# A change to a kernel

A Trainium2 kernel in raw Bass. Each change is traced through the code before it is run; then its result is given, and at the end why.

## The inputs

From the reference program:

~~~python
D_MODEL = 1024
BATCH = 1
SEQ = 256
DEPTH = 2
ATTN_WIDTH = D_MODEL // 2
HEAD_DIM = 64
N_ATTN_HEADS = ATTN_WIDTH // HEAD_DIM
DILATED_PATTERNS = ((128, 1), (512, 4), (2048, 16))
REL_BUCKETS = 32
REL_MAX_DISTANCE = 1024
SSM_WIDTH = D_MODEL - ATTN_WIDTH
SSM_GROUP = 16
SSM_GROUPS = SSM_WIDTH // SSM_GROUP
SSM_STATE = 64
STEP_MIN = 1e-3
STEP_MAX = 1e-1
PEER_HEADS = 8
PEER_KEYS = 128
PEER_EXPERTS = PEER_KEYS * PEER_KEYS
PEER_QUERY_DIM = 128
PEER_TOPK = 16
PEER_CHUNK = 128
EPS = 1e-6
NEG_INF = -1e30
kernel_name = "hybrid_dilated_attn_s5_peer_encoder"
_drawn_inputs = setup_inputs
def setup_inputs(seed: int = 0) -> dict:
    key = jax.random.key(seed)
    ks = jax.random.split(key, 24)
    f32 = jnp.float32
    def nrm(k, shape, scale):
        return jax.random.normal(k, shape, f32) * scale
    mix_in = 3 * ATTN_WIDTH + SSM_WIDTH
    ssm_shape = (DEPTH, 2, SSM_GROUPS, SSM_STATE)
    return {
        "x": nrm(ks[0], (BATCH, SEQ, D_MODEL), 1.0),
        "w_in": nrm(ks[1], (DEPTH, D_MODEL, mix_in), D_MODEL ** -0.5),
        "w_out": nrm(ks[2], (DEPTH, D_MODEL, D_MODEL), D_MODEL ** -0.5),
        "rel_bias": nrm(ks[3], (REL_BUCKETS, N_ATTN_HEADS), 0.5),
        "g_attn": 1.0 + nrm(ks[4], (DEPTH, ATTN_WIDTH), 0.05),
        "g_ssm": 1.0 + nrm(ks[5], (DEPTH, SSM_WIDTH), 0.05),
        "norm_mix": 1.0 + nrm(ks[6], (DEPTH, D_MODEL), 0.05),
        "norm_ffn": 1.0 + nrm(ks[7], (DEPTH, D_MODEL), 0.05),
        "lam_re": -0.5 + nrm(ks[8], ssm_shape, 0.01),
        "lam_im": math.pi * jnp.arange(SSM_STATE, dtype=f32) + nrm(ks[9], ssm_shape, 0.01),
        "log_step": jax.random.uniform(ks[10], (DEPTH, 2, SSM_GROUPS), f32,
                                       minval=math.log(STEP_MIN), maxval=math.log(STEP_MAX)),
        "b_re": nrm(ks[11], (DEPTH, 2, SSM_GROUPS, SSM_STATE, SSM_GROUP), (2 * SSM_GROUP) ** -0.5),
        "b_im": nrm(ks[12], (DEPTH, 2, SSM_GROUPS, SSM_STATE, SSM_GROUP), (2 * SSM_GROUP) ** -0.5),
        "c_re": nrm(ks[13], (DEPTH, 2, SSM_GROUPS, SSM_GROUP, SSM_STATE), (2 * SSM_STATE) ** -0.5),
        "c_im": nrm(ks[14], (DEPTH, 2, SSM_GROUPS, SSM_GROUP, SSM_STATE), (2 * SSM_STATE) ** -0.5),
        "d_skip": nrm(ks[15], (DEPTH, SSM_WIDTH), 1.0),
        "w_glu": nrm(ks[16], (DEPTH, SSM_WIDTH, 2 * SSM_WIDTH), SSM_WIDTH ** -0.5),
        "w_query": nrm(ks[17], (DEPTH, D_MODEL, PEER_HEADS * PEER_QUERY_DIM), D_MODEL ** -0.5),
        "sub_keys": nrm(ks[18], (DEPTH, 2, PEER_HEADS, PEER_KEYS, PEER_QUERY_DIM // 2),
                         (PEER_QUERY_DIM // 2) ** -0.5),
        "expert_u": nrm(ks[19], (DEPTH, PEER_EXPERTS, D_MODEL), D_MODEL ** -0.5),
        "expert_v": nrm(ks[20], (DEPTH, PEER_EXPERTS, D_MODEL), PEER_HEADS ** -0.5),
        "norm_final": 1.0 + nrm(ks[21], (D_MODEL,), 0.05),
    }
def setup_inputs(seed=0):
    import zlib
    import numpy as np
    out = dict(_drawn_inputs(seed))
    spreads = {}
    factors = {}
    for name, (base, spread) in spreads.items():
        noise = np.random.default_rng([zlib.crc32(name.encode()), seed]).standard_normal(out[name].shape)
        drawn = base * np.exp(spread * noise) if base else spread * noise
        out[name] = __import__('jax').numpy.asarray(drawn.astype(out[name].dtype))
    for name, factor in factors.items():
        out[name] = (out[name] * factor).astype(out[name].dtype)
    return out
~~~

## The kernel

This version passes the check below. Parts that the changes do not touch are left out, as marked.

~~~python
import concourse.bass as bass
from concourse import mybir
from contextlib import ExitStack
F32 = mybir.dt.float32
F32R = mybir.dt.float32r
U32 = mybir.dt.uint32
ALU = mybir.AluOpType
ACT = mybir.ActivationFunctionType
AX = mybir.AxisListType
P = 128
D = 1024
S = 256
DEPTH = 2
AW = 512
HD = 64
NH = 8
NQ = 4
DC = D // P
TT = S // P
NT = 8
PAIRS = NT // 2
PH = 8
PK = 128
TOPK = 16
EPS = 1e-6
ROUND = 12582912.0
GRID14 = 768.0
TWO_PI_A = 6.28125
TWO_PI_B = 0.0019353071795864769
INV_TWO_PI = 0.15915494309189535
TWO_PI_BELOW = 6.28318501
HALF_PI = 1.5707963267948966
LOWEST = -3.0e38
NCONST = 3 * P + 32
TOEP = 2 * S
HEAD_UPS = 6
EARLY = HEAD_UPS * PH
AHEAD = 8
HOT = 4
BATCHES = 4
N_BATCH = S // HOT
EARLY_LD = EARLY // 4
U_LD = EARLY // 4 + (PK - EARLY) // 2
GATE_BANKS = 3
FREE_AHEAD = 3
GAP_AHEAD = 10
V_LD = EARLY_LD + (PK - EARLY) // 2
assert HOT * BATCHES * PK == 2 * D
assert EARLY % 8 == 0 and (PK - EARLY) % 8 == 0
def encoder(nc, x, w_in, w_out, w_glu, w_query, keys, expert_u, expert_v, rel_bias, gains,
            norm_final, ssm_par, ssm_b, ssm_c, consts, bucket_rows, out):
    ctx = ExitStack()
    with ctx:
        def sb(name, shape, dt=F32):
            return ctx.enter_context(nc.sbuf_tensor(name, shape, dt))
        def sem(name):
            return ctx.enter_context(nc.semaphore(name))
        cst = sb("cst", [P, NCONST])
        ident, antiident, iota = cst[:, 0:P], cst[:, P:2 * P], cst[:, 2 * P:3 * P]
        steps_ab = cst[:, 3 * P:3 * P + 32]
        iota16 = cst[:, 2 * P:2 * P + TOPK]
        gain = sb("gain", [P, 28])
        g_mix, g_ffn, g_cat, d_skip = gain[:, 0:8], gain[:, 8:16], gain[:, 16:24], gain[:, 24:28]
# ... lines 64 to 89 left out
        def take(words):
            at[0] += words
            assert at[0] <= PK * S
            return arena[:, at[0] - words:at[0]]
# ... lines 94 to 105 left out
        FIRST_READ = -(-at[0] // S)
# ... lines 107 to 145 left out
        def again(words):
            return take(words)
# ... lines 148 to 172 left out
        SCORE_BANK = (2, 4)
        MAG_BANK = 3
        ps = ctx.enter_context(nc.psum_tensor("ps", [P, 8, 512], F32))
        toep_d = nc.dram_tensor("toep_scratch", [NH, TOEP], F32, kind="Internal")
        x_d = nc.dram_tensor("x_scratch", [P, TT * D], F32, kind="Internal")
# ... lines 178 to 207 left out
        s_qk_sb = sem("s_qk_sb")
        s_v_sb = sem("s_v_sb")
        s_turns = sem("s_turns")
        s_tab = sem("s_tab")
# ... lines 212 to 226 left out
        s_pv = sem("s_pv")
# ... lines 228 to 241 left out
        s_qh = sem("s_qh")
        s_sc = sem("s_sc")
        s_sc_sb = sem("s_sc_sb")
        s_sc_used = sem("s_sc_used")
        s_topd = sem("s_topd")
        s_gexp = sem("s_gexp")
        s_sel = sem("s_sel")
        s_seltr = sem("s_seltr")
        s_selT = sem("s_selT")
        s_hhi = sem("s_hhi")
        s_hlo = sem("s_hlo")
        s_hot1 = sem("s_hot1")
        s_hot2 = [sem(f"s_hot2_{i}") for i in range(2)]
        s_gated = sem("s_gated")
        s_hot_free = sem("s_hot_free")
        s_gmul = sem("s_gmul")
        s_gates = sem("s_gates")
        s_u_ld = [sem(f"s_u_ld{i}") for i in range(2)]
        s_v_ld = [sem(f"s_v_ld{i}") for i in range(2)]
        s_vu_ld = [sem(f"s_vu_ld{i}") for i in range(2)]
        s_uv_ld = [sem(f"s_uv_ld{i}") for i in range(2)]
        s_u_hi = sem("s_u_hi")
        s_v_hi = sem("s_v_hi")
        s_u_lo = sem("s_u_lo")
        s_v_lo = sem("s_v_lo")
        s_u_mm = sem("s_u_mm")
        s_v_mm = sem("s_v_mm")
        s_gelu = sem("s_gelu")
        s_wt = sem("s_wt")
        s_xback = sem("s_xback")
        s_gfin = sem("s_gfin")
        s_fin = sem("s_fin")
        s_out = sem("s_out")
        block = ctx.enter_context(nc.Block())
        def col(ap, i, n=1):
            return ap[:, bass.ds(i, n)]
        def over(ap, n):
            return ap.unsqueeze(1).broadcast_to([ap.shape[0], n, ap.shape[1]])
        @block.sync
        def _(sp):
            for a in range(TT):
                sp.dma_start(xs[:, a, :], x[a * P:(a + 1) * P, :]).then_inc(s_xin, 16)
            sp.dma_start(cst[:, :], consts).then_inc(s_const, 16)
            sp.wait_ge(s_relones, 1)
            sp.dma_start(rel_sb[0:32, :], rel_bias).then_inc(s_rel, 16)
            sp.dma_start(rows_sb, bucket_rows).then_inc(s_rel, 16)
            overlap = bass.AP(toep_d, 0, [[1, P], [TOEP, NH], [1, 3 * P]])
            def load_u(l, c, s):
                sp.dma_start(u_raw[s][:, :, :], expert_u[bass.ds(l * PK + c, 1), :, :]
                             .rearrange("o p n -> (o p) n").rearrange("p (k n) -> p k n", k=DC)).then_inc(s_u_ld[s], 16)
            def load_v(l, c, dst, signal):
                sp.dma_start(dst, expert_v[bass.ds(l * PK + c, 1), :, :]
                             .rearrange("o p n -> (o p) n")).then_inc(signal, 16)
            def load_w(it, kind, n, signal):
                sp.dma_start(w_slot[:, kind:kind + n, :, :],
                             w_in[bass.ds(it, 1), :, kind * D:(kind + n) * D].rearrange("o p n -> (o p) n")
                             .rearrange("p (m k n) -> p m k n", m=n, k=DC)).then_inc(signal, 16)
            def load_c(it):
                sp.dma_start(c_raw, ssm_c[bass.ds(it, 1), :, :].rearrange("o p n -> (o p) n")
                             .rearrange("p (n r m) -> p n r m", n=NT, r=2)).then_inc(s_c_ld, 16)
            def load_b(it, half):
                sp.wait_ge(s_bu, NT * it + 4 + 4 * half)
                n = NT * P
                sp.dma_start(b_f[:, half * n:(half + 1) * n],
                             ssm_b[bass.ds(it, 1), :, half * n:(half + 1) * n].rearrange("o p n -> (o p) n"))\
                    .then_inc(s_b_ld[half], 16)
            def first_load(l, part):
                if part == 0:
                    load_w(l * NQ, 3, 1, s_w_u)
                elif part == 1:
                    load_w(l * NQ, 0, 2, s_w_qk)
                elif part == 2:
                    load_w(l * NQ, 2, 1, s_w_v)
                    load_c(l * NQ)
                else:
                    sp.dma_start(gain[:, :], gains[bass.ds(l, 1), :, :].rearrange("o p n -> (o p) n"))\
                        .then_inc(s_gain, 16)
                    sp.wait_ge(s_toep_d, 16)
                    sp.dma_start(bias, overlap).then_inc(s_bias, 16)
            def layer(l, more):
                sp.wait_ge(s_layer, 1 + l)
                sp.dma_start(par, ssm_par[bass.ds(l, 1), :, :, :].rearrange("o p k n -> (o p) k n"))\
                    .then_inc(s_par, 16)
                with sp.Fori(0, NQ - 1) as q:
                    it = l * NQ + q
                    load_b(it, 0)
                    sp.wait_ge(s_proj, 3 * it + 4)
                    load_w(it + 1, 3, 1, s_w_u)
                    load_b(it, 1)
                    sp.wait_ge(s_proj, 3 * it + 5)
                    sp.sem_inc(s_w_free, 1)
                    load_w(it + 1, 0, 2, s_w_qk)
                    sp.wait_ge(s_c_tmp, 1 + it + 1)
                    load_c(it + 1)
                    sp.wait_ge(s_proj, 3 * it + 6)
                    load_w(it + 1, 2, 1, s_w_v)
                load_b(l * NQ + NQ - 1, 0)
                load_b(l * NQ + NQ - 1, 1)
                sp.wait_ge(s_proj, 3 + (l + 1) * 3 * NQ)
                sp.dma_start(w_glu_sb, w_glu[bass.ds(l, 1), :, :].rearrange("o p n -> (o p) n")
                             .rearrange("p (k n) -> p k n", k=4)).then_inc(s_wglu, 16)
                sp.wait_ge(s_y, 4 + (l + 1) * NT * NQ)
                sp.dma_start(w_out_sb, w_out[bass.ds(l, 1), :, :].rearrange("o p n -> (o p) n")
                             .rearrange("p (k n) -> p k n", k=DC)).then_inc(s_wout, 16)
                def first_u(k):
                    sp.dma_start(early_raw[k], expert_u[bass.ds(l * PK + k, 1), :, :]
                                 .rearrange("o p n -> (o p) n")).then_inc(s_u_ld[k] if k < 2 else s_uv_ld[k - 2], 16)
                sp.wait_ge(s_ysum, 1 + NQ * (l + 1))
                for k in range(4):
                    first_u(k)
                sp.wait_ge(s_x1, TT * (l + 1))
                sp.dma_start(x_d.ap(), xs_f).then_inc(s_spill, 16)
                def load_head(h, s):
                    ih = l * PH + h
                    sp.dma_start(wq_slot[:, s, :, :], w_query[bass.ds(ih, 1), :, :]
                                 .rearrange("o p n -> (o p) n").rearrange("p (k n) -> p k n", k=DC))\
                        .then_inc(s_wq[s], 16)
                    sp.dma_start(key_slot[:, s, :], keys[bass.ds(ih, 1), :, :]
                                 .rearrange("o p n -> (o p) n")).then_inc(s_wq[s], 16)
                def next_u(c, s):
                    sp.wait_ge(s_u_lo, l * PK + c - 1)
                    load_u(l, c, s)
                def next_v(c, s):
                    sp.wait_ge(s_v_lo, l * PK + c - 1)
                    load_v(l, c, v_raw[s], s_v_ld[s])
                def early_v(c, k):
                    load_v(l, c, early_raw[k], s_vu_ld[k] if k < 2 else s_v_ld[k - 2])
                def early_u(c, k):
                    sp.dma_start(early_raw[k], expert_u[bass.ds(l * PK + c, 1), :, :]
                                 .rearrange("o p n -> (o p) n")).then_inc(s_u_ld[k] if k < 2 else s_uv_ld[k - 2], 16)
                def head_loads(h, s, following, ups):
                    if following:
                        sp.wait_ge(s_sc, 1 + l * PH + h + 1)
                        load_head(h + 2, s)
                    for j in range(ups):
                        c = h * HEAD_UPS + j + 4
                        sp.wait_ge(s_u_lo, l * PK + c - 3)
                        early_u(c, (s * HEAD_UPS + j) % 4)
                for s in range(2):
                    load_head(s, s)
                with sp.Fori(0, PH // 2 - 1) as hp:
                    for s in range(2):
                        head_loads(hp * 2 + s, s, True, HEAD_UPS)
                head_loads(PH - 2, 0, False, HEAD_UPS)
                head_loads(PH - 1, 1, False, HEAD_UPS - 4)
                for c in range(EARLY, EARLY + AHEAD):
                    sp.wait_ge(s_u_lo, l * PK + c - (3 if c < EARLY + 2 else 1))
                    load_u(l, c, c % 2)
                for s in range(2):
                    sp.wait_ge(s_u_lo, l * PK + EARLY + AHEAD - 1 + s)
                    early_v(s, s)
                sp.wait_ge(s_hot_free, 4 + (l + 1) * N_BATCH)
                early_v(2, 2)
                early_v(3, 3)
                with sp.Fori(0, EARLY // 4 - 1) as i:
                    for k in range(4):
                        sp.wait_ge(s_v_lo, l * PK + i * 4 + k + 1)
                        early_v(i * 4 + k + 4, k)
                for s in range(2):
                    sp.wait_ge(s_v_lo, l * PK + EARLY - 3 + s)
                    load_u(l, EARLY + AHEAD + s, s)
                for s in range(2):
                    next_v(EARLY + s, s)
                for j in range(8):
                    next_v(EARLY + j + 2, j % 2)
                    next_u(EARLY + AHEAD + j + 2, j % 2)
                    if j == 0:
                        sp.wait_ge(s_wt, l * PK + FIRST_READ)
                        sp.dma_start(xs_f, x_d.ap()).then_inc(s_xback, 16)
                    elif more and j < 5:
                        first_load(l + 1, j - 1)
                with sp.Fori(0, (PK - EARLY - AHEAD - 10) // 2) as i:
                    for s in range(2):
                        next_v(i * 2 + s + EARLY + 10, s)
                        next_u(i * 2 + s + EARLY + AHEAD + 10, s)
                for c in range(PK - AHEAD, PK):
                    next_v(c, c % 2)
            for part in range(4):
                first_load(0, part)
            with sp.Fori(0, DEPTH - 1) as l:
                layer(l, True)
            layer(DEPTH - 1, False)
            sp.wait_ge(s_layer, 1 + DEPTH)
            sp.dma_start(gfin, norm_final.partition_broadcast(P)).then_inc(s_gfin, 16)
            sp.wait_ge(s_fin, 1)
            sp.dma_start(out.rearrange("(a p) n -> p a n", p=P), xn).then_inc(s_out, 16)
            sp.wait_ge(s_out, 16)
        @block.tensor
        def _(pe):
            pe.wait_ge(s_const, 16)
            pe.wait_ge(s_rel, 32)
            pe.matmul(ps[0:NH, 0, :], rel_sb, rows_sb, start=True, stop=True).then_inc(s_toep_mm, 1)
            AHEAD_BANK = (6, 6, 7, 7, 4, 4, 5, 5)
            AHEAD_HALF = (0, 1, 0, 1, 0, 1, 0, 1)
            def transposes(src, a, sem_done):
                for c in range(DC):
                    m = pe.transpose(ps[:, 2 * a + c // 4, (c % 4) * P:(c % 4 + 1) * P],
                                     src[:, a, c * P:(c + 1) * P], ident)
                    if c % 4 == 3:
                        m.then_inc(sem_done, 1)
            with pe.Fori(0, DEPTH) as l:
                pe.wait_ge(s_toep_sb, 1)
                for a in range(TT):
                    pe.wait_ge(s_xn, 4 * l + a + 1)
                    transposes(xn, a, s_tr)
                def project(q, kind, lo, hi):
                    it = l * NQ + q
                    if lo == 0 and kind == 3:
                        pe.wait_ge(s_w_u, 16 * (it + 1))
                        pe.wait_ge(s_v_sb, 1 + it)
                    if lo == 0 and kind == 0:
                        pe.wait_ge(s_w_qk, 16 * (it + 1))
                        pe.wait_ge(s_qk_sb, 1 + it)
                    if lo == 0 and kind == 2:
                        pe.wait_ge(s_w_v, 16 * (it + 1))
                        pe.wait_ge(s_u_sb, it + 1)
                    if kind == 2:
                        for a in range(lo, hi):
                            for k in range(DC):
                                m = pe.matmul(ps[:, 1, a * P:(a + 1) * P], hT[:, k, a * P:(a + 1) * P],
                                              w_slot[:, 2, k, :], start=(k == 0), stop=(k == DC - 1))
                    else:
                        bank, o = {3: (1, S), 0: (0, 0), 1: (0, S)}[kind]
                        for k in range(lo, hi):
                            m = pe.matmul(ps[:, bank, o:o + S], w_slot[:, kind, k, :], hT[:, k, :],
                                          start=(k == 0), stop=(k == DC - 1))
                    if hi == (TT if kind == 2 else DC) and kind != 0:
                        m.then_inc(s_proj, 1)
                def b_pair(q, p):
                    it, half = l * NQ + q, p // 2
                    if p % 2 == 0:
                        pe.wait_ge(s_b_ld[half], 16 * (it + 1))
                    if p == 0:
                        pe.wait_ge(s_u_sb, it + 1)
                    pe.wait_ge(s_pp, it * NT + 2 * p + 2)
                    for r in range(2):
                        for n in (2 * p, 2 * p + 1):
                            rows = slice(32 * (n % 4), 32 * (n % 4) + 32)
                            m = pe.matmul(ps[:, 5 + n % 2, r * S:(r + 1) * S], b_sb[rows, n, r, :],
                                          u_all[rows, q, n // 4, :], start=True, stop=True)
                            if r:
                                m.then_inc(s_bu, 1)
                def c_pair(q, p):
                    it = l * NQ + q
                    if p == 0:
                        pe.wait_ge(s_ysum, 1 + it)
                        pe.wait_ge(s_c, 1 + it + 1)
                    pe.wait_ge(s_outc, 2 + it * NT + 2 * p + 2)
                    pe.wait_ge(s_outs, 2 + it * NT + 2 * p + 2)
                    for j, (kind, part) in enumerate(((0, 0), (1, 1), (2, 0), (2, 1))):
                        for n in (2 * p, 2 * p + 1):
                            k, o = n % 4, n // 4 * S
                            src = (outc, outs, outs, outc)[j][n % 4]
                            m = pe.matmul(ps[32 * k:32 * k + 32, 7, o:o + S], c_sb[q % 2][:, kind, n, :],
                                          src[:, part, :], start=(j == 0), stop=(j == 3))
                            if j == 3:
                                m.then_inc(s_y, 1)
                def scores(q, head):
                    it = l * NQ + q
                    pe.wait_ge(s_qk_sb, 1 + it + 1)
                    pe.wait_ge(s_attn, 1 + it)
                    for a in range(TT):
                        dst = ps[:, SCORE_BANK[head], a * S:(a + 1) * S]
                        pe.matmul(dst, antiident, bias[:, bass.ds(q * 2 + head, 1), P - a * P:P - a * P + S]
                                  .rearrange("p o n -> p (o n)"), start=True, stop=False)
                        m = pe.matmul(dst, qT[head * HD:(head + 1) * HD, a * P:(a + 1) * P],
                                      kT[head * HD:(head + 1) * HD, :], start=False, stop=True)
                    m.then_inc(s_score, 1)
                def prob_transposes(q, head):
                    it = l * NQ + q
                    pe.wait_ge(s_exp, it * 2 + head + 1)
                    pe.wait_ge(s_pT, 1 + it * 2 + head)
                    for a in range(TT):
                        for b in range(TT):
                            o = a * S + b * P
                            m = pe.transpose(ps[:, SCORE_BANK[head], o:o + P], probs[:, 2 * head + a, b * P:(b + 1) * P],
                                             ident)
                    m.then_inc(s_ptr, 1)
                def values(q, head):
                    it = l * NQ + q
                    pe.wait_ge(s_v_sb, 1 + it + 1)
                    pe.wait_ge(s_pT, 1 + it * 2 + head + 1)
                    for a in range(TT):
                        s = 2 * head + a
                        for b in range(TT):
                            m = pe.matmul(ps[:, 2, s * HD:(s + 1) * HD], pT[:, a, b, :],
                                          v_sb[:, b, head * HD:(head + 1) * HD],
                                          start=(b == 0), stop=(b == TT - 1))
                    if head:
                        m.then_inc(s_pv, 1)
                def attention(q, s, late):
                    if (s, late) == (0, True):
                        if q == 0:
                            pe.wait_ge(s_bias, 16 * (l + 1))
                        scores(q, 0)
                    if (s, late) == (1, False):
                        scores(q, 1)
                    if (s, late) == (2, False):
                        prob_transposes(q, 0)
                    if (s, late) == (2, True):
                        values(q, 0)
                    if (s, late) == (3, False):
                        prob_transposes(q, 1)
                    if (s, late) == (3, True):
                        values(q, 1)
                def projections(q, s, late):
                    for kind, lo, hi in {(0, False): ((3, 0, 4),), (0, True): ((3, 4, 8),), (1, False): ((0, 0, 3),),
                                         (1, True): ((0, 3, 8),), (2, False): ((1, 0, 3),), (2, True): ((1, 3, 8),),
                                         (3, False): ((2, 0, 1),), (3, True): ((2, 1, 2),)}[s, late]:
                        project(q, kind, lo, hi)
                pe.wait_ge(s_hT, (2 * l + 1) * 4)
                project(0, 3, 0, DC)
                project(0, 0, 0, DC)
                b_pair(0, 0)
                project(0, 1, 0, DC)
                project(0, 2, 0, TT)
                b_pair(0, 1)
                for g in range(NQ * PAIRS):
                    q, s = divmod(g, PAIRS)
                    if s:
                        attention(q, s, False)
                    if q + 1 < NQ:
                        projections(q + 1, s, False)
                    if g + 2 < NQ * PAIRS:
                        b_pair((g + 2) // PAIRS, (g + 2) % PAIRS)
                    if g:
                        c_pair((g - 1) // PAIRS, (g - 1) % PAIRS)
                    if q + 1 < NQ:
                        projections(q + 1, s, True)
                    attention(q, s, True)
                c_pair(NQ - 1, PAIRS - 1)
                pe.wait_ge(s_wglu, 16 * (l + 1))
                pe.wait_ge(s_yT, 1 + NQ * (l + 1))
                pe.wait_ge(s_attn, 1 + NQ * (l + 1))
                for a in range(TT):
                    for half in range(2):
                        for k in range(4):
                            m = pe.matmul(ps[:, 2 * a + half, :], yT[:, k, a * P:(a + 1) * P],
                                          w_glu_sb[:, k, half * AW:(half + 1) * AW],
                                          start=(k == 0), stop=(k == 3))
                    m.then_inc(s_glu, 1)
                def w_out_half(a, half):
                    for k in range(DC):
                        m = pe.matmul(ps[:, 4 + 2 * a + half, :], mixT[:, k, a * P:(a + 1) * P],
                                      w_out_sb[:, k, half * 512:(half + 1) * 512],
                                      start=(k == 0), stop=(k == DC - 1))
                    m.then_inc(s_wo, 1)
                pe.wait_ge(s_mixn, 2 * l + 1)
                transposes(mixn, 0, s_mixtr)
                pe.wait_ge(s_mixT, 4 * l + 2)
                pe.wait_ge(s_wout, 16 * (l + 1))
                w_out_half(0, 0)
                pe.wait_ge(s_mixn, 2 * l + 2)
                transposes(mixn, 1, s_mixtr)
                w_out_half(0, 1)
                pe.wait_ge(s_mixT, 4 * l + 4)
                w_out_half(1, 0)
                pe.wait_ge(s_xn, 4 * l + 3)
                transposes(xn, 0, s_tr)
                w_out_half(1, 1)
                pe.wait_ge(s_xn, 4 * l + 4)
                transposes(xn, 1, s_tr)
                def up(c, hl, bank, o):
                    n = l * PK + c
                    pe.wait_ge(s_u_lo, n + 1)
                    terms = ((0, 0), (0, 1), (1, 0))
                    for k in range(DC):
                        for j, (wp, hp_) in enumerate(terms):
                            m = pe.matmul(ps[:, bank, o:o + S], hl[:, wp, k, :], h_hl[:, hp_, k, :],
                                          start=(k == 0 and j == 0), stop=(k == DC - 1 and j == 2))
                    m.then_inc(s_u_mm, 1)
                def up_early(c, k):
                    pe.wait_ge(s_gelu, 2 + l * PK + c - 1)
                    up(c, early_hl[k], 4 + k % 2, 0)
                def up_ahead(c, j, hl):
                    up(c, hl, AHEAD_BANK[j], AHEAD_HALF[j] * S)
                def down(c, s, first=False, last=False):
                    n = l * PK + c
                    pe.wait_ge(s_v_lo, n + 1)
                    pe.wait_ge(s_wt, n + 1)
                    terms = ((0, 0), (0, 1), (1, 0))
                    for a in range(TT):
                        for j, (wp, vp) in enumerate(terms):
                            for half in range(2):
                                m = pe.matmul(ps[:, 2 * a + half, :], w_hl[s][:, wp, a * P:(a + 1) * P],
                                              v_hl[s][:, vp, half * 512:(half + 1) * 512],
                                              start=(first and j == 0), stop=(last and j == 2))
                    m.then_inc(s_v_mm, 1)
                def query(h, s, nth):
                    pe.wait_ge(s_wq[s], 32 * (l * (PH // 2) + nth + 1))
                    for k in range(DC):
                        m = pe.matmul(ps[:, 6, 0:S], wq_slot[:, s, k, :], hT[:, k, :],
                                      start=(k == 0), stop=(k == DC - 1))
                    m.then_inc(s_q, 1)
                def head_scores(h, s):
                    ih = l * PH + h
                    pe.wait_ge(s_qh, ih + 1)
                    pe.wait_ge(s_sc_sb, 1 + ih)
                    for half in range(2):
                        for a in range(TT):
                            m = pe.matmul(ps[:, half, a * PK:(a + 1) * PK],
                                          qh[half * 64:half * 64 + 64, a * P:(a + 1) * P],
                                          key_slot[half * 64:half * 64 + 64, s, :], start=True, stop=True)
                    m.then_inc(s_sc, 1)
                def head(h, s, following, nth):
                    for j in range(HEAD_UPS):
                        up_early(h * HEAD_UPS + j, (s * HEAD_UPS + j) % 4)
                        if following and j == 2:
                            query(h + 1, 1 - s, nth)
                        if following and j == 4:
                            head_scores(h + 1, 1 - s)
                pe.wait_ge(s_hT, (2 * l + 2) * 4)
                query(0, 0, 0)
                pe.wait_ge(s_hlo, TT * (l + 1))
                head_scores(0, 0)
                with pe.Fori(0, PH // 2 - 1) as hp:
                    head(hp * 2, 0, True, hp)
                    head(hp * 2 + 1, 1, True, hp + 1)
                head(PH - 2, 0, True, PH // 2 - 1)
                head(PH - 1, 1, False, 0)
                up_ahead(EARLY, 0, early_hl[0])
                up_ahead(EARLY + 1, 1, early_hl[1])
                pe.wait_ge(s_sel, l + 1)
                for k in range(3):
                    for a in range(TT):
                        m = pe.transpose(ps[:, 2 + k // 2, (k % 2) * S + a * P:(k % 2) * S + (a + 1) * P],
                                         sel[:, k, a, :, :].rearrange("p h j -> p (h j)"), ident)
                m.then_inc(s_seltr, 1)
                up_ahead(EARLY + 2, 2, early_hl[2])
                pe.wait_ge(s_selT, l + 1)
                ahead = FREE_AHEAD
                for t in range(N_BATCH):
                    b, batch = t % BATCHES, l * N_BATCH + t
                    pe.wait_ge(s_gates, batch + 2)
                    pe.wait_ge(s_gated, batch + 1)
                    pe.wait_ge(s_hot2[t % 2], l * (N_BATCH // 2) + t // 2 + 1)
                    for j in range(HOT):
                        m = pe.matmul(ps[:, t % GATE_BANKS, j * P:(j + 1) * P], hot2[t % 3][:, j, :].bitcast(F32),
                                      hot1[b][:, j, :], start=True, stop=True)
                    m.then_inc(s_hot_free, 1)
                    if t % GAP_AHEAD == GAP_AHEAD - 3 and ahead < AHEAD:
                        if ahead == 4:
                            pe.wait_ge(s_gelu, 2 + l * PK + EARLY)
                        up_ahead(EARLY + ahead, ahead, early_hl[ahead % 4])
                        ahead += 1
                assert ahead == AHEAD
                down(0, 0, first=True)
                down(1, 1)
                with pe.Fori(0, EARLY // 2 - 1) as i:
                    for s in range(2):
                        down(i * 2 + s + 2, s)
                with pe.Fori(0, (PK - EARLY) // 8 - 1) as i:
                    for j in range(8):
                        c = i * 8 + j + EARLY
                        down(c, j % 2)
                        if j % 2 == 0:
                            pe.wait_ge(s_gelu, 2 + l * PK + c + 2)
                        up_ahead(c + AHEAD, j, early_hl[j % 2])
                for c in range(PK - AHEAD, PK):
                    down(c, c % 2, last=(c == PK - 1))
        @block.scalar
        def _(act):
            AHEAD_BANK = (6, 6, 7, 7, 4, 4, 5, 5)
            AHEAD_HALF = (0, 1, 0, 1, 0, 1, 0, 1)
            def fenced(func=ACT.Copy):
                act.activation(fence[0:1, 0:1], fence[0:1, 1:2], func)
            def table_of(func):
                act.drain()
                act.activation(fence[0:1, 0:1], fence[0:1, 1:2], func)
            act.wait_ge(s_toep_mm, 1)
            act.activation(toep_sb, ps[0:NH, 0, :], ACT.Copy).then_inc(s_toep_sb, 1)
            act.wait_ge(s_toep_sb, 1)
            act.dma_start(toep_d.ap(), toep_sb).then_inc(s_toep_d, 16)
            act.wait_ge(s_memset, 1)
            def squares(src, n, j, scratch):
                return act.activation(scratch[:, 0:n], src, ACT.Square, accum_out=stat[:, j:j + 1])
            with act.Fori(0, DEPTH) as l:
                table_of(ACT.Sqrt)
                act.wait_ge(s_layer, 1 + l)
                for a in range(TT):
                    act.wait_ge(s_xin, 16 * (a + 1))
                    squares(xs[:, a, :], D, a, turn_f)
                    act.drain()
                    act.activation(stat[:, 2 + a:3 + a], stat[:, a:a + 1], ACT.Sqrt, bias=eps_c,
                                   scale=1.0 / D).then_inc(s_rms, 1)
                act.wait_ge(s_par, 16 * (l + 1))
                act.activation(sm[:, 0, :], par[:, 2, :], ACT.Exp).then_inc(s_p1, 1)
                act.wait_ge(s_p2, l + 1)
                act.activation(sm[:, 3, :], sm[:, 2, :], ACT.Exp)
                act.activation(sm[:, 9, :], sm[:, 7, :], ACT.Sin, scale=TWO_PI_BELOW)
                act.activation(sm[:, 8, :], sm[:, 7, :], ACT.Abs)
                act.drain()
                act.activation(sm[:, 10, :], sm[:, 8, :], ACT.Sin, scale=-TWO_PI_BELOW, bias=half_pi_c)\
                    .then_inc(s_p3, 1)
                def angles(g):
                    tiles = slice(g % PAIRS * 2, g % PAIRS * 2 + 2)
                    act.wait_ge(s_turns, l * NQ * PAIRS + g + 1)
                    act.activation(tab[:, 1, tiles, :], tab[:, 0, tiles, :], ACT.Abs)
                    act.drain()
                    act.activation(tab[:, 0, tiles, :], tab[:, 0, tiles, :], ACT.Sin, scale=TWO_PI_BELOW)
                    act.activation(tab[:, 1, tiles, :], tab[:, 1, tiles, :], ACT.Sin, scale=-TWO_PI_BELOW,
                                   bias=half_pi_c).then_inc(s_tab, 1)
                def copy_u(q):
                    act.drain()
                    act.wait_ge(s_proj, 3 + 3 * (l * NQ + q) + 1)
                    fenced()
                    for r, src in enumerate((ps[:, 1, S:2 * S], ps[:, 1, S:2 * S][:, ::-1])):
                        m = act.activation(u_all[:, q, r, :], src, ACT.Copy)
                    m.then_inc(s_u_sb, 1)
                def copy_qk(q):
                    act.wait_ge(s_proj, 3 + 3 * (l * NQ + q) + 2)
                    act.activation(qT, ps[:, 0, 0:S], ACT.Copy, scale=HD ** -0.5)
                    act.activation(kT, ps[:, 0, S:2 * S], ACT.Copy).then_inc(s_qk_sb, 1)
                def copy_v(q):
                    act.wait_ge(s_proj, 3 + 3 * (l * NQ + q) + 3)
                    act.wait_ge(s_pv, 1 + l * NQ + q)
                    act.activation(v_sb, ps[:, 1, 0:S].rearrange("p (a n) -> p a n", a=TT), ACT.Copy)\
                        .then_inc(s_v_sb, 1)
                def copy_c(q):
                    it = l * NQ + q
                    act.wait_ge(s_c_tmp, 1 + it + 1)
                    if q >= 2:
                        act.wait_ge(s_y, 4 + (it - 1) * NT)
                    act.activation(c_sb[q % 2][:, 0, :, :], c_tmp[:, 0, :, :], ACT.Copy)
                    act.activation(c_sb[q % 2][:, 1, :, :], c_tmp[:, 0, :, :], ACT.Copy, scale=-1.0)
                    act.activation(c_sb[q % 2][:, 2, :, :], c_tmp[:, 2, :, :], ACT.Copy).then_inc(s_c, 1)
                def exps(q, head):
                    act.wait_ge(s_max, (l * NQ + q) * 2 + head + 1)
                    for a in range(TT):
                        s = 2 * head + a
                        m = act.activation(probs[:, s, :], ps[:, SCORE_BANK[head], a * S:(a + 1) * S], ACT.Exp,
                                           bias=stat[:, 8 + s:9 + s], accum_out=stat[:, 12 + s:13 + s])
                    m.then_inc(s_exp, 1)
                def copy_probs(q, head):
                    act.wait_ge(s_ptr, 1 + (l * NQ + q) * 2 + head + 1)
                    act.activation(pT, ps[:, SCORE_BANK[head], :].rearrange("p (s a n) -> p s a n", s=2, a=TT), ACT.Copy)\
                        .then_inc(s_pT, 1)
                def gelu_y(q):
                    act.drain()
                    act.wait_ge(s_ysum, 1 + l * NQ + q + 1)
                    fenced(ACT.Gelu)
                    act.activation(yT[:, q, :], ysum[:, 1, :], ACT.Gelu).then_inc(s_yT, 1)
                copy_u(0)
                copy_qk(0)
                angles(0)
                angles(1)
                copy_v(0)
                angles(2)
                copy_c(0)
                for q in range(NQ):
                    more = q + 1 < NQ
                    angles(q * PAIRS + 3)
                    if q:
                        gelu_y(q - 1)
                    if more:
                        copy_u(q + 1)
                    exps(q, 0)
                    exps(q, 1)
                    if more:
                        angles(q * PAIRS + 4)
                    copy_probs(q, 0)
                    if more:
                        angles(q * PAIRS + 5)
# ... lines 805 to 824 left out
                def high_u(c, s, nth):
                    act.wait_ge(s_u_ld[s], 16 * (l * U_LD + nth + 1))
                    act.wait_ge(s_u_mm, 2 + l * PK + c - 1)
                    act.activation(u_hl[s][:, 0, :, :], u_raw[s][:, :, :], ACT.Copy).then_inc(s_u_hi, 1)
                def high_early(c, k, nth, free=True):
                    if k < 2:
                        act.wait_ge(s_u_ld[k], 16 * (l * U_LD + nth + 1))
                    else:
                        act.wait_ge(s_uv_ld[k - 2], 16 * (l * EARLY_LD + nth + 1))
                    if free:
                        act.wait_ge(s_u_mm, 2 + l * PK + c - 3)
                    act.activation(early_hl[k][:, 0, :, :], early_raw[k].rearrange("p (k n) -> p k n", k=DC),
                                   ACT.Copy).then_inc(s_u_hi, 1)
                def high_ahead(j):
                    act.wait_ge(s_u_ld[j % 2], 16 * (l * U_LD + EARLY_LD + j // 2 + 1))
                    act.wait_ge(s_u_mm, 2 + l * PK + EARLY + j - 3)
                    act.activation(early_hl[j % 4][:, 0, :, :], u_raw[j % 2][:, :, :], ACT.Copy).then_inc(s_u_hi, 1)
# ... lines 842 to 854 left out
                def high_v(c, s, raw, signal, nth):
                    act.wait_ge(signal, 16 * nth)
                    act.wait_ge(s_v_mm, 2 + l * PK + c - 1)
                    act.activation(v_hl[s][:, 0, :], raw, ACT.Copy).then_inc(s_v_hi, 1)
                def gelu_early(c, s):
                    act.drain()
                    act.wait_ge(s_u_mm, 2 + l * PK + c + 1)
                    fenced(ACT.Gelu)
                    act.activation(gates[:, bass.ds(c, 1), :].rearrange("p o t -> p (o t)"), ps[:, 4 + s, 0:S],
                                   ACT.Gelu).then_inc(s_gelu, 1)
                def gelu(c, j):
                    n = l * PK + c
                    if j % 2 == 0:
                        act.wait_ge(s_u_mm, 2 + n + 2)
                    act.wait_ge(s_wt, n - 1)
                    o = AHEAD_HALF[j] * S
                    act.activation(act_w[:, j % 2, :], ps[:, AHEAD_BANK[j], o:o + S], ACT.Gelu).then_inc(s_gelu, 1)
                def copy_q(h):
                    act.wait_ge(s_q, l * PH + h + 1)
                    act.activation(qh, ps[:, 6, 0:S], ACT.Copy).then_inc(s_qh, 1)
                def copy_scores(h):
                    ih = l * PH + h
                    act.wait_ge(s_sc, 1 + ih + 1)
                    act.wait_ge(s_sc_used, 1 + ih)
                    act.activation(sc, ps[:, 0:2, 0:S].rearrange("p b (a n) -> p b a n", a=TT), ACT.Copy)\
                        .then_inc(s_sc_sb, 1)
# ... lines 881 to 896 left out
                with act.Fori(0, PH // 2 - 1) as hp:
                    head(hp * 2, 0, True, hp * 3)
                    head(hp * 2 + 1, 1, True, hp * 3)
                head(PH - 2, 0, True, 3 * PH // 2 - 3)
                head(PH - 1, 1, False, 3 * PH // 2 - 3, last=True)
                act.wait_ge(s_topd, l + 1)
                act.activation(sel[:, 2, :, :, :], sel[:, 2, :, :, :], ACT.Exp).then_inc(s_gexp, 1)
# ... lines 904 to 909 left out
                def hot_second(t):
                    act.wait_ge(s_hot_free, l * N_BATCH + t + 2)
                    if t > 1:
                        act.wait_ge(s_hot2[1], l * (N_BATCH // 2) + t // 2)
                    for j in range(HOT):
                        o = t * HOT + j
                        act.activation(apart[:, j, :], iota, ACT.Square, scale=-1.0, bias=sel_T[:, 1, o:o + 1])
                    act.drain()
                    act.activation(hot2[t % 3], apart[:, :, :], ACT.Relu, scale=-1.0, bias=one_c)\
                        .then_inc(s_hot2[1], 1)
# ... lines 920 to 938 left out
                def late(i, j, ups):
                    c = i * 8 + j + EARLY
                    if j % 2 == 0:
                        gelu(c, j)
                        gelu(c + 1, j + 1)
                    high_v(c, j % 2, v_raw[j % 2], s_v_ld[j % 2], l * V_LD + EARLY_LD + i * 4 + j // 2 + 1)
                    if ups:
                        high_u(c + AHEAD, j % 2, i * 4 + j // 2 + EARLY_LD + AHEAD // 2)
                last = (PK - EARLY) // 8 - 1
                with act.Fori(0, last) as i:
                    for j in range(8):
                        late(i, j, True)
                for j in range(8):
                    late(last, j, False)
# ... lines 953 to 961 left out
        def _(dve):
# ... lines 963 to 974 left out
            dve.sem_inc(s_bu, NT)
            for counter in (s_layer, s_c, s_c_tmp, s_qk_sb, s_v_sb, s_attn, s_pT, s_pv, s_ysum, s_yT,
                            s_ptr, s_sc, s_sc_sb, s_sc_used):
                dve.sem_inc(counter, 1)
            def tt(o, a, b, op):
                return dve.tensor_tensor(o, a, b, op)
            with dve.Fori(0, DEPTH) as l:
                def normed(a, count):
                    dve.wait_ge(s_rms, count)
                    dve.reciprocal(stat[:, 4 + a:5 + a], stat[:, 2 + a:3 + a])
                    dve.drain()
                    dve.tensor_scalar(xn[:, a, :], xs[:, a, :], stat[:, 4 + a:5 + a], None, ALU.mult)\
                        .then_inc(s_xn, 1)
                def gained(dst, a, g, transposed, count, done):
                    for j in range(2):
                        dve.wait_ge(transposed, count + 2 * a + j + 1)
                        tt(dst[:, 4 * j:4 * j + 4, a * P:(a + 1) * P],
                           ps[:, 2 * a + j, :].rearrange("p (c t) -> p c t", c=4),
                           g[:, 4 * j:4 * j + 4].unsqueeze(2).broadcast_to([P, 4, P]), ALU.mult).then_inc(done, 1)
# ... lines 994 to 1022 left out
                def wide(i):
                    return sm[:, i, :].unsqueeze(2).broadcast_to([P, n_all, 32])
# ... lines 1025 to 1052 left out
                def two(j, n):
                    return over(tab[:, j, n % NT, :], 2)
                def turn_in(q, n):
                    s, it = n % 2, l * NQ + q
                    if s == 0:
                        dve.wait_ge(s_tab, it * PAIRS + n // 2 + 1)
                    dve.wait_ge(s_bu, NT + it * NT + n + 1)
                    dve.wait_ge(s_drive, it * NT + n + 1)
                    src = ps[:, 5 + s, :].rearrange("p (r t) -> p r t", r=2)
                    tt(turn[:, s, :, :], src, two(1, n), ALU.mult)
                    tt(turn2[:, s, :, :], src, two(0, n), ALU.mult).then_inc(s_pp, 1)
                def scan(q, n):
                    s, it = n % 2, l * NQ + q
                    dve.wait_ge(s_drive, 2 + it * NT + n + 1)
                    dve.wait_ge(s_outc, it * NT + n + 1)
                    dve.wait_ge(s_outs, it * NT + n + 1)
                    r_all = ps[:, MAG_BANK, q * NT + n:q * NT + n + 1].broadcast_to([P, S])
                    for r in range(2):
                        dve.tensor_tensor_scan(state[:, s, r, :], r_all, drive[:, s, r, :], 0.0,
                                               ALU.mult, ALU.add).then_inc(s_state, 1)
                def row_max(q, head):
                    dve.wait_ge(s_score, (l * NQ + q) * 2 + head + 1)
                    dve.tensor_reduce(stat[:, 8 + 2 * head:10 + 2 * head],
                                      ps[:, SCORE_BANK[head], :].rearrange("p (a n) -> p a n", a=TT), AX.X, ALU.max,
                                      negate=True).then_inc(s_max, 1)
                def attn_out(q):
                    dve.wait_ge(s_pv, 1 + l * NQ + q + 1)
                    dve.reciprocal(stat[:, 24:28], stat[:, 12:16])
                    dve.drain()
                    for s in range(4):
                        m = dve.tensor_scalar(attn[:, s % 2, (q * 2 + s // 2) * HD:(q * 2 + s // 2 + 1) * HD],
                                              ps[:, 2, s * HD:(s + 1) * HD], stat[:, 24 + s:25 + s], None,
                                              ALU.mult)
                    m.then_inc(s_attn, 1)
                def y_sum(q):
                    it = l * NQ + q
                    dve.wait_ge(s_y, 4 + (it + 1) * NT)
                    dve.scalar_tensor_tensor(ysum[:, 0, :], u_all[:, q, 0, :], d_skip[:, q:q + 1], ps[:, 7, 0:S],
                                             ALU.mult, ALU.add)
                    dve.drain()
                    dve.wait_ge(s_yT, 1 + it)
                    tt(ysum[:, 1, :], ysum[:, 0, :], ps[:, 7, S:2 * S][:, ::-1], ALU.add).then_inc(s_ysum, 1)
# ... lines 1095 to 1148 left out
                def gated_mix(a):
                    dve.wait_ge(s_sig, l * TT + a + 1)
                    tt(ssm[:, a, :], ps[:, 2 * a, :], ssm[:, a, :], ALU.mult).then_inc(s_ssm, 1)
                    dve.wait_ge(s_rms, 6 * l + 2 + a + 1)
                    r = 20 + 2 * a
                    dve.reciprocal(stat[:, r:r + 2], stat[:, r:r + 2])
                    dve.drain()
                    dve.tensor_scalar(mixn[:, a, 0:AW], attn[:, a, :], stat[:, r:r + 1], None, ALU.mult)
                    dve.tensor_scalar(mixn[:, a, AW:D], ssm[:, a, :], stat[:, r + 1:r + 2], None, ALU.mult)\
                        .then_inc(s_mixn, 1)
                def add_x(a, half):
                    dve.wait_ge(s_wo, 4 * l + 2 * a + half + 1)
                    o = xs[:, a, half * 512:(half + 1) * 512]
                    m = tt(o, o, ps[:, 4 + 2 * a + half, :], ALU.add)
                    if half:
                        m.then_inc(s_x1, 1)
                def low_h(a):
                    dve.wait_ge(s_hhi, TT * l + a + 1)
                    cols = slice(a * P, (a + 1) * P)
                    tt(h_hl[:, 1, :, cols], hT[:, :, cols], h_hl[:, 0, :, cols].bitcast(F32), ALU.subtract)\
                        .then_inc(s_hlo, 1)
# ... lines 1170 to 1250 left out
                def low_ahead(j):
                    dve.wait_ge(s_u_hi, l * PK + EARLY + j + 1)
                    dve.wait_ge(s_u_lo, l * PK + EARLY + j)
                    tt(early_hl[j % 4][:, 1, :, :], u_raw[j % 2][:, :, :], early_hl[j % 4][:, 0, :, :].bitcast(F32),
                       ALU.subtract).then_inc(s_u_lo, 1)
                def gate_early(t):
                    dve.wait_ge(s_hot_free, BATCHES + l * N_BATCH + t + 1)
                    place = gates[:, 0:EARLY, t * HOT:(t + 1) * HOT]
                    tt(place, place, ps[:, t % GATE_BANKS, :].rearrange("p (t c) -> p c t", c=PK)[:, 0:EARLY, :],
                       ALU.mult).then_inc(s_gmul, 1)
# ... lines 1261 to 1271 left out
                def low_v(c, s, raw):
                    dve.wait_ge(s_v_hi, l * PK + c + 1)
                    tt(v_hl[s][:, 1, :], raw, v_hl[s][:, 0, :].bitcast(F32), ALU.subtract)\
                        .then_inc(s_v_lo, 1)
                def low_u(c, s):
                    dve.wait_ge(s_u_hi, l * PK + c + 1)
                    tt(u_hl[s][:, 1, :, :], u_raw[s][:, :, :], u_hl[s][:, 0, :, :].bitcast(F32), ALU.subtract)\
                        .then_inc(s_u_lo, 1)
                def weights_early(c, s):
                    dve.wait_ge(s_v_mm, 2 + l * PK + c - 1)
                    g = gates[:, bass.ds(c, 1), :].rearrange("p o t -> p (o t)")
                    dve.tensor_scalar(w_hl[s][:, 0, :], g, 1.0, None, ALU.mult)
                    dve.drain()
                    tt(w_hl[s][:, 1, :], g, w_hl[s][:, 0, :].bitcast(F32), ALU.subtract).then_inc(s_wt, 1)
# ... lines 1286 to 1328 left out
            def tt(o, a, b, op):
                return pool.tensor_tensor(o, a, b, op)
            def low_early(l, c, k):
                pool.wait_ge(s_u_hi, l * PK + c + 1)
                tt(early_hl[k][:, 1, :, :], early_raw[k].rearrange("p (k n) -> p k n", k=DC),
                   early_hl[k][:, 0, :, :].bitcast(F32), ALU.subtract).then_inc(s_u_lo, 1)
            def low_ahead(l, j):
                pool.wait_ge(s_u_hi, l * PK + EARLY + j + 1)
                tt(early_hl[j % 4][:, 1, :, :], u_raw[j % 2][:, :, :],
                   early_hl[j % 4][:, 0, :, :].bitcast(F32), ALU.subtract).then_inc(s_u_lo, 1)
# ... lines 1339 to 1341 left out
                    def f(i):
                        return sm[:, i, q * NT:(q + 1) * NT].unsqueeze(2).broadcast_to([P, NT, 32])
# ... lines 1344 to 1356 left out
                def drives(q, n):
                    s, it = n % 2, l * NQ + q
                    pool.wait_ge(s_pp, 2 + it * NT + n + 1)
                    pool.wait_ge(s_state, 2 * (it * NT + n) + 2)
                    tt(drive[:, s, 0, :], turn[:, s, 0, :], turn2[:, s, 1, :], ALU.add)
                    tt(drive[:, s, 1, :], turn[:, s, 1, :], turn2[:, s, 0, :], ALU.subtract).then_inc(s_drive, 1)
                def turn_out(q, n):
                    it = l * NQ + q
                    pool.wait_ge(s_state, 4 + 2 * (it * NT + n + 1))
                    pool.wait_ge(s_y, it * NT + n + 1)
                    for dst, j, done in ((outc, 1, s_outc), (outs, 0, s_outs)):
                        tt(dst[n % 4], state[:, n % 2, :, :], over(tab[:, j, n, :], 2), ALU.mult).then_inc(done, 1)
# ... lines 1369 to 1389 left out
def kernel(x, w_in, w_out, rel_bias, g_attn, g_ssm, norm_mix, norm_ffn, lam_re, lam_im, log_step,
# ... lines 1391 to 1395 left out
    L = DEPTH
    def lay(a, shape, perm, to):
        return np.ascontiguousarray(np.asarray(a).reshape(shape).transpose(perm).reshape(to))
    def columns(a, n):
        return np.asarray(a).reshape(L, n, P).transpose(0, 2, 1)
# ... lines 1401 to 1410 left out
    def per_state(a):
        return np.asarray(a).reshape(L, 2, NQ, 4, 2, 64).transpose(0, 4, 5, 2, 1, 3).reshape(L, P, 32)
# ... lines 1413 to 1448 left out
    args = [nc.dram_tensor(f"in_{k}", a.shape, mybir.dt.from_np(a.dtype), kind="ExternalInput").ap()
            for k, a in ins.items()]
    args.append(nc.dram_tensor("out_x", (S, D), F32, kind="ExternalOutput").ap())
# ... lines 1452 to 1455 left out
~~~

## The check

Each version is built for the chip and then run in the instruction-level simulator with its race detector on. The run must end, and the outputs must be finite and agree with the reference within bounds. A version can fail by a data race, a semaphore race, a deadlock, NaN or inf, wrong values, a read of memory that it has not written, or a refusal by the build. The simulator fills memory that was never written with NaN and refuses most reads of bytes that still belong to an earlier tile. The race detector takes semaphore waits and drains, with what follows from them, as order. Queue order serves between TensorE's matmuls and transposes, except in the row-tile case below; on another engine it does not order a compute instruction's write after an earlier compute instruction's read, whatever the distance. It also counts as data races, when nothing orders them, two engines on one PSUM bank and 32-partition quadrant, reads included; two matmuls from different row tiles of one tiling mode into one bank and quadrant; and two Pool instructions in which different Q7 cores both read or both write the same 16 partitions, the cores being counted from each operand's start partition. A wait on an engine's compute instruction covers its earlier compute instructions. Most reads of SBUF or PSUM bytes last written under another tensor's name are refused, padding included.

## Change 1, to the kernel above

~~~diff
--- before.py
+++ after.py
@@ -439,8 +439,12 @@
                                      src[:, a, c * P:(c + 1) * P], ident)
                     if c % 4 == 3:
                         m.then_inc(sem_done, 1)
+            def keep_busy(n, bank):
+                for _ in range(n):
+                    pe.matmul(ps[:, bank, 0:S], ident, cst[:, 0:S], start=True, stop=True)
             with pe.Fori(0, DEPTH) as l:
                 pe.wait_ge(s_toep_sb, 1)
+                keep_busy(10, 7)
                 for a in range(TT):
                     pe.wait_ge(s_xn, 4 * l + a + 1)
                     transposes(xn, a, s_tr)
@@ -562,12 +566,16 @@
                         attention(q, s, False)
                     if q + 1 < NQ:
                         projections(q + 1, s, False)
+                    elif s:
+                        keep_busy(4, 1)
                     if g + 2 < NQ * PAIRS:
                         b_pair((g + 2) // PAIRS, (g + 2) % PAIRS)
                     if g:
                         c_pair((g - 1) // PAIRS, (g - 1) % PAIRS)
                     if q + 1 < NQ:
                         projections(q + 1, s, True)
+                    elif s:
+                        keep_busy(3, 1)
                     attention(q, s, True)
                 c_pair(NQ - 1, PAIRS - 1)
                 pe.wait_ge(s_wglu, 16 * (l + 1))
@@ -599,8 +607,10 @@
                 pe.wait_ge(s_xn, 4 * l + 3)
                 transposes(xn, 0, s_tr)
                 w_out_half(1, 1)
+                keep_busy(6, 3)
                 pe.wait_ge(s_xn, 4 * l + 4)
                 transposes(xn, 1, s_tr)
+                keep_busy(4, 7)
                 def up(c, hl, bank, o):
                     n = l * PK + c
                     pe.wait_ge(s_u_lo, n + 1)
~~~

### Trace

1. The diff, hunk by hunk.
 - `keep_busy(n, bank)`: n fp32 matmuls of `ident` by `cst[:, 0:S]` into columns 0:256 of a bank, with start and stop set and no semaphore.
 - `keep_busy(10, 7)` at the head of each layer.
 - `keep_busy(4, 1)` and `keep_busy(3, 1)` in bank 1 for q=3, s=1..3.
 - `keep_busy(6, 3)` before the `s_xn` wait for `4 * l + 4`; `keep_busy(4, 7)` after `transposes(xn, 1, s_tr)`.

2. Are the operands legal and written? `ident` is `cst[:, 0:P]`, and `cst[:, 0:S]` covers `ident` and `antiident`. The tensor is `[P, 416]` fp32 in SBUF, filled by the DMA on `s_const`; `pe.wait_ge(s_const, 16)` precedes every call. The output is 256 fp32 columns, half a bank. The Trainium skill's PSUM page says a `first_mm` matmul clears the bits of the whole bank over the quadrants it writes, so an open accumulation group in banks 1, 3 or 7 would be harmed; each place is checked for that below. The shape is K=128, M=128, so no row tile is split. No semaphore count moves.

3. Layer head, bank 7. At l=0 the only earlier printed PSUM use is the toeplitz matmul in bank 0. At l=1 the last bank-7 users are `up_ahead` with j=2,3 (c=122,123), read by `gelu`. Is that read finished? The previous layer's last `down(127, 1)` waits `s_wt` at 128. Weights 127 consume the `act_w` made by `gelu(127, 7)`, which follows `gelu(122)` and `gelu(123)` on the scalar queue. The late weights are unprinted, but `gelu` waiting `s_wt` for `n - 1` to reuse `act_w` shows that dependence. The next bank-7 content is `c_pair`, whose j=0 starts fresh, on the same engine.

4. Attention tail, bank 1. For q=3 there is no further projection, so no group is open. The earlier readers are `copy_u(3)` and `copy_v(3)`. `copy_u(3)` is closed: `b_pair(3, 0)` at g=10 waits `s_u_sb`. Does anything order `copy_v(3)`, which reads `ps[:, 1, 0:S]`, before the first new write at g=13?
 Layer 0: `copy_v(3)` waits `s_proj` 15 and `s_pv` 4, the latter from `values(2, 1)` at the end of g=11. It may therefore still be pending when g=12 starts. The direct wait, `s_v_sb` in `values(3, 0)`, comes only at g=14.

5. Indirect waits before g=13's first filler: `scores(3, 0)` and `scores(3, 1)` wait `s_qk_sb` 5 and `s_attn` 4. Neither alone names `copy_v(3)`. At g=12, `b_pair(3, 2)` waits `s_pp` at 24+4+2=30, which is `turn_in(3, 5)`; that needs `s_tab` 15, from `angles(14)`. A wait on that scalar instruction covers earlier scalar work.
 In the prologue the order is `copy_v(0)`, then `angles(2)`; the same order at q=2 would put `copy_v(3)` before `angles(14)` and close the access. The lines that place `copy_v(q + 1)` against `angles(q * PAIRS + 6)` are left out, so this point is not proved. If they stand the other way, the scalar read and the filler write share bank 1 unordered.

6. Later trips in bank 1. At g=13, `b_pair(3, 3)` waits `s_pp` 32, hence `s_tab` 16, which is `angles(15)`. That is the first printed action of scalar iteration q=3, after the work of iteration q=2. So `keep_busy(3, 1)` at g=13 and all fillers at g=14 and 15 depend less on the gap; `values(3, 0)` at g=14 also waits `s_v_sb` outright for later ones. Afterwards the GLU matmuls overwrite bank 1 with `start=(k == 0)` on the same engine. The only exposed call is the first.

7. `keep_busy(6, 3)`. Bank 3 last held `transposes(mixn, 1, s_mixtr)`. `pe.wait_ge(s_mixT, 4 * l + 4)` before `w_out_half(1, 0)` covers its evacuation. The scan magnitudes in `MAG_BANK` were already overwritten by the GLU. `transposes(xn, 1)` then rewrites the bank in queue order on TensorE. The concurrent evacuation of `transposes(xn, 0)` is in banks 0 and 1. Safe.

8. `keep_busy(4, 7)`. Bank 7 holds `w_out_half(1, 1)`, bank 4+2+1, which `add_x(1, 1)` reads. Could the filler overwrite a live sum? It follows `pe.wait_ge(s_xn, 4 * l + 4)`; that normalization uses `xs[:, 1, :]` after the addition, on the same vector queue, so the read is covered. Next, `query` uses bank 6 and `up_early` banks 4 and 5; bank 7 waits for `up_ahead` j=2.

9. Weighing: banks 3 and 7 close on printed waits, values are never consumed, and no count changes. The riskiest new access is the first `keep_busy(4, 1)` at g=13 against `copy_v(3)`; `b_pair(3, 2)`'s `pe.wait_ge(s_pp, it * NT + 2 * p + 2)` closes it provided the scalar order of the prologue is kept. The forecast is a pass, with a bank-1 data race as the main alternative.

Verdict before the run: it passes the check (chance of passing: 66 in 100).

### Result

The version failed with a data race.

~~~text
PsumBankConflict: PSUM bank conflict (core 0): PE WRITE(ps) and the earlier Activation READ(ps) both use PSUM bank 1, partitions 0-31, and nothing orders them: the earlier instruction is Activation instruction #115 and engine PE is only synchronized with Activation instructions through #108.
Prior Instruction I-4515 : ACT Activation wait:S[s_pv]>=R[Activation_tmp_4413] out=[dt.float32@arena_set+7168:[[32768, 128], [1, 256]]] in=[dt.float32@ps_set+512:[[4096, 128], [1, 256]], 0, 1, 0] func=ActivationFunctionType.Copy  update:S[s_v_sb]++1
Current Instruction I-1584 :  PE Matmult out=[dt.float32@ps_set+512:[[4096, 128], [1, 256]]] in=[dt.float32@cst_set:[[416, 128], [1, 256]], dt.float32@cst_set:[[416, 128], [1, 128]]] start_tensor_calc=True stop_tensor_calc=True tile_size=(128, 128) tile_position=(0, 0) 
~~~

## Trying a fix

Steps 4 and 5 name this: PE's `keep_busy(4, 1)` at g=13 overwrites bank 1 beside `copy_v(3)`, Activation #115; PE is synchronized through #108. Step 5 miscounts: `s_pp` starts at 2, so 30 is `turn_in(3, 3)`, `angles(13)`. The filler must first wait for `copy_v(3)`'s `s_v_sb` increment.

~~~diff
--- before.py
+++ after.py
@@ -568,4 +568,5 @@
                         projections(q + 1, s, False)
                     elif s:
+                        pe.wait_ge(s_v_sb, 1 + l * NQ + q + 1)
                         keep_busy(4, 1)
                     if g + 2 < NQ * PAIRS:
~~~

The count equals the one in `values(3, 0)`, so every bank 1 filler now follows the read. Deadlock is the new risk: `copy_v(3)` needs `s_proj` 15 and `s_pv` 4, both issued by the end of g=11, and likely precedes `angles(14)`, which `b_pair(3, 3)` needs next. No count changes. The fillers in banks 3 and 7 rest partly on left-out readers, so a hidden second conflict remains possible but unlikely. Chance of passing: 89 in 100.

The patched version passed the check.

The run confirms that the `s_v_sb` wait removes the conflict, with no deadlock; it was not repeated on a chip. It is a cure: the copy now ends before any bank 1 filler of that layer. Every filler stays, but those at g=13 lose their possible overlap with `copy_v(3)`. The waits at g=14 and g=15 repeat a count already met. The forecast's order of `copy_v(3)` before `angles(14)` rests on left-out lines.

## Why change 1 failed

The check counts two engines on one PSUM bank and quadrant as a race when nothing orders them. Before the change, `project`'s `pe.wait_ge(s_v_sb, 1 + it)` guarded bank 1 before kind 3, and `values(3, 0)` before the GLU matmuls. Neither waits for `copy_v(3)` before the first filler. A chip is exposed too: v can be overwritten before it is copied, and the Trainium skill's PSUM page makes simultaneous access a collision error.

The trace in hindsight. Step 5 found the right pair but overlooked the preset of `s_pp`. The printed lines show it: `b_pair(0, 0)` waits for `s_pp` 2 before any of its products exist, while the first `turn_in` waits for those products, and `drives` counts from `2 + it * NT + n + 1`. The true tie, `angles(13)`, is printed right after `copy_probs(q, 0)`. `copy_v(3)` comes later, since its `s_pv` needs `copy_probs(2, 1)`.

Step 6 repeats the slip: `s_pp` 32 is `turn_in(3, 5)`, needing `angles(14)`, not `angles(15)`. The fillers at g=14 have another tie: `prob_transposes(3, 0)` waits for `s_exp` 7, from `exps(3, 0)`, which likely follows `copy_v(3)` on the scalar queue. For `keep_busy(3, 1)` at g=13, step 6's "The only exposed call is the first" was therefore not shown. Step 9 rested on the same link. Its claim that banks 3 and 7 close on printed waits also says too much: for bank 7 at the layer head, step 3 itself leans on weights that are not printed. In the patched version the direct wait makes both links unnecessary.

To carry over. When filler matmuls reuse a PSUM bank, look for the wait that the bank's regular writer makes on its reader's semaphore, and require it, or another wait that covers the same read, before the filler. Subtract a semaphore's preset before turning an indirect wait's count into an instruction.
